# A change to a kernel

A Trainium2 kernel in raw Bass. Each change is traced through the code before it is run; then its result is given, and at the end why.

## The inputs

From the reference program:

~~~python
D_MODEL = 1024
BATCH = 1
SEQ = 512
DEPTH = 1
MEM_LEN = 256
HG_HEADS = 4
HG_KEY_DIM = 128
HG_VAL_DIM = 128
HG_KW = HG_HEADS * HG_KEY_DIM
HG_VW = HG_HEADS * HG_VAL_DIM
HG_CHUNK = 64
ATT_Q_HEADS = 8
ATT_KV_HEADS = 2
ATT_GROUP = ATT_Q_HEADS // ATT_KV_HEADS
ATT_HEAD_DIM = 64
ATT_QW = ATT_Q_HEADS * ATT_HEAD_DIM
ATT_KVW = ATT_KV_HEADS * ATT_HEAD_DIM
WINDOW = 128
ATT_BLOCK = 128
ROPE_THETA = 500000.0
ROT_DIM = ATT_HEAD_DIM // 4
MEM_HEADS = 4
MEM_HEAD_DIM = D_MODEL // MEM_HEADS
D_FF = 2816
CONV_WIDTH = 3
NORM_EPS = 1e-6
IN_SPLITS = (HG_KW, HG_KW, HG_KW, HG_VW, HG_VW, ATT_QW, ATT_KVW, ATT_KVW, D_MODEL, D_MODEL)
IN_COLS = sum(IN_SPLITS)
SPLIT_IDX = [int(c) for c in np.cumsum(IN_SPLITS)[:-1]]
DEPTH_2 = 2
N_EVEN = (DEPTH_2 + 1) // 2
N_ODD = DEPTH_2 // 2
POOL_WINDOWS = (2, 4, 8, 16)
POOL_GROUPS = len(POOL_WINDOWS)
POOL_DIM = D_MODEL // 2
POOL_GROUP_DIM = POOL_DIM // POOL_GROUPS
MLA_HEADS = 8
QK_NOPE_DIM = D_MODEL // 16
Q_BLOCK = 128
def setup_inputs(seed=0):
    out = dict(first_inputs(seed))
    for name, value in second_inputs(seed + 1).items():
        if name != "x":
            out[name + "_2"] = value
    return out
def setup_inputs(seed=0):
    import zlib
    import numpy as np
    out = dict(_drawn_inputs(seed))
    spreads = {}
    factors = {'norm_mix': 3.517,
     'hg_norm': 5.359,
     'attn_sink': 64.0,
     'norm_mem': 8.0,
     'norm_mem_kv': 8.0,
     'norm_ffn': 2.682,
     'conv_b': 7.71,
     'a_q_a_norm_2': 8.0,
     'a_kv_a_norm_2': 5.766,
     'a_q_head_norm_2': 8.0,
     'a_k_head_norm_2': 8.0,
     'ffn2_norm_2': 7.688,
     'a_pool_scale_2': 7.448}
    for name, (base, spread) in spreads.items():
        noise = np.random.default_rng([zlib.crc32(name.encode()), seed]).standard_normal(out[name].shape)
        drawn = base * np.exp(spread * noise) if base else spread * noise
        out[name] = __import__('jax').numpy.asarray(drawn.astype(out[name].dtype))
    for name, factor in factors.items():
        out[name] = (out[name] * factor).astype(out[name].dtype)
    return out
~~~

## The kernel

This version passes the check below. Parts that the changes do not touch are left out, as marked.

~~~python
from contextlib import ExitStack
import numpy as np
import concourse.bass as bass
from concourse import mybir
F32 = mybir.dt.float32
F32R = mybir.dt.float32r
U8 = mybir.dt.uint8
I32 = mybir.dt.int32
ALU = mybir.AluOpType
ACT = mybir.ActivationFunctionType
AX = mybir.AxisListType
P = 128
S = 512
# ... lines 14 to 18 left out
HEADS = 4
HK = 128
BLK = S // P
WIN_HEADS, WIN_KV, WIN_D = 8, 2, 64
WIN_TILES = WIN_HEADS // 2
# ... lines 24 to 69 left out
def row(tensor, i):
    if isinstance(i, int):
        return tensor[:, i, :]
    return tensor[:, bass.ds(i, 1), :].rearrange("p a n -> p (a n)")
# ... lines 74 to 79 left out
def build(nc, stream, x_in, mem_in, pos_in, par_in, const_in, out):
    ctx = ExitStack()
    with ctx:
# ... lines 83 to 87 left out
            return at[0] - nbytes
        def place(name, offset, shape, dt=F32):
            return nc.alloc_sbuf_tensor_at(name, shape, dt, offset=offset)
        H_AT, XH_AT, XL_AT = take(KT * TILE), take(KT * TILE), take(KT * TILE)
        W_AT = [take(4 * CW) for _ in range(6)]
        HID = take(2 * FT * TILE)
        TMP = take(2 * 4 * (S + 8) + 2 * TILE)
        def hid(tile):
            return HID + TILE * tile
        h = place("h", H_AT, [P, KT, S])
        x_hi = place("x_hi", XH_AT, [P, KT, S], F32R)
        x_lo = place("x_lo", XL_AT, [P, KT, S], F32R)
        stage = [place(f"stage{i}", W_AT[i], [P, CW]) for i in range(2)]
        w_hi = [place(f"w_hi{i}", W_AT[2 + i], [P, CW], F32R) for i in range(2)]
        w_lo = [place(f"w_lo{i}", W_AT[4 + i], [P, CW], F32R) for i in range(2)]
        gate_b = place("gate_b", TMP, [P, 2, S + 8])
        up_b = place("up_b", TMP + 2 * 4 * (S + 8), [P, 2, S])
        rstd = place("rstd", take(TILE), [P, S])
        ssum = place("ssum", take(TILE), [P, S])
        sq = place("sq", take(TILE), [P, S])
        par = place("par", take(4 * NPAR), [P, NPAR])
        const2 = place("const2", take(4 * 2 * P), [P, 2 * P])
        ident, ones = const2[:, 0:P], const2[:, P:2 * P]
        small = place("small", take(4 * 64), [P, 64])
        ls_mask = place("ls_mask", take(7 * P), [P, 7, P], U8)
        ROPE = take(2 * TILE)
        rope_c = place("rope_c", ROPE, [P, S])
        rope_s = place("rope_s", ROPE + TILE, [P, S])
        assert at[0] <= 229344
        f_hi = place("f_hi", HID, [P, FT, S], F32R)
        f_lo = place("f_lo", hid(FT), [P, FT, S], F32R)
        qf = place("qf", hid(0), [P, 12, S])
        v_nat = place("v_nat", hid(12), [P, BLK, HEADS * HK])
        g_silu = place("g_silu", hid(16), [P, HEADS, S])
        late = place("late", hid(4), [P, 4, S])
        late_att = place("late_att", hid(8), [P, 4, S])
        rec_hi = place("rec_hi", hid(26), [P, HEADS, S], F32R)
        rec_lo = place("rec_lo", hid(30), [P, HEADS, S], F32R)
        att_hi = place("att_hi", hid(34), [P, WIN_TILES, S], F32R)
        att_lo = place("att_lo", hid(38), [P, WIN_TILES, S], F32R)
        mrg_hi = place("mrg_hi", hid(12), [P, KT, S], F32R)
        mrg_lo = place("mrg_lo", hid(0), [P, KT, S], F32R)
        QQ = [place(f"QQ{e}", hid(20 if e == 0 else 34), [P, 2, S]) for e in range(2)]
        KK = [place(f"KK{e}", hid(22 if e == 0 else 36), [P, 2, S]) for e in range(2)]
        TA = [place(f"TA{e}", hid(24 if e == 0 else 38), [P, 2, S // 2]) for e in range(2)]
        TB = [place(f"TB{e}", hid(25 if e == 0 else 39), [P, 2, S // 4]) for e in range(2)]
        KC = [sq, ssum]
        A = [place(f"A{e}", hid(40) if e == 0 else TMP, [P, BLK, S]) for e in range(2)]
        qa = place("qa", hid(0), [P, WIN_TILES, S])
        k_f = place("k_f", TMP, [P, S])
        w_s = [place(f"w_s{e}", XH_AT + 3 * e * TILE, [P, 3, S]) for e in range(2)]
# ... lines 139 to 145 stand in the diff
        k_z = [place(f"k_z{p}", hid(17 + p), [P, S]) for p in range(2)]
        pos_i = place("pos_i", hid(34), [P, S], I32)
        ang = place("ang", hid(35), [P, S])
        turns = place("turns", hid(36), [P, S])
        mask_f = place("mask_f", hid(38), [P, 7, P])
        sq8 = place("sq8", hid(0), [P, KT, S])
        r_diag = place("r_diag", hid(42), [P, BLK, P])
        sq_b = place("sq_b", ROPE, [P, 2, S])
        both_sum = up_b[:, 0, :]
        r_col = small[:, 48:52]
        mem_raw = place("mem_raw", XH_AT + 12 * TILE, [P, KT, MEM])
        mem_hi = place("mem_hi", hid(20), [P, KT, MEM], F32R)
        mem_lo2 = [place("mem_lo0", hid(24), [P, KT // 2, MEM], F32R), place("mem_lo1", hid(42), [P, KT // 2, MEM], F32R)]
        mem_r, mem_t = rope_c[:, 0:MEM], rope_s[:, :].rearrange("p (a n) -> p a n", a=2)
        def mem_lo(k):
            return mem_lo2[k // 4][:, k % 4]
        km_hi = place("km_hi", hid(0), [P, KT, MEM], F32R)
        km_lo = place("km_lo", hid(4), [P, KT, MEM], F32R)
        vm_hi = place("vm_hi", hid(8), [P, 2, D], F32R)
        vm_lo = place("vm_lo", hid(12), [P, 2, D], F32R)
        qm = place("qm", ROPE, [P, 2, S])
        qm_hi = [place(f"qm_hi{e}", hid(24 - 8 * e), [P, 2, S], F32R) for e in range(2)]
        qm_lo = [place(f"qm_lo{e}", hid(26 - 8 * e), [P, 2, S], F32R) for e in range(2)]
        m_p = [place(f"m_p{e}", hid(20 + 2 * e), [P, BLK, MEM]) for e in range(2)]
        pm_hi = place("pm_hi", TMP, [P, 2, S], F32R)
        pm_lo = place("pm_lo", TMP + 2 * TILE, [P, 2, S], F32R)
        mo_hi = place("mo_hi", hid(28), [P, KT, S], F32R)
        mo_lo = place("mo_lo", hid(36), [P, KT, S], F32R)
        PAD = 8
        u_p = place("u_p", hid(0), [P, 4, PAD + S])
        lat = place("lat", hid(5), [P, 6, S])
        lat_hi = place("lat_hi", hid(11), [P, 5, S], F32R)
        lat_lo = place("lat_lo", hid(16), [P, 5, S], F32R)
        lat_q2 = place("lat_q2", hid(21), [P, 5, S])
        lat_r = place("lat_r", hid(29), [P, 2, S])
        pl_hi = place("pl_hi", hid(21), [P, 4, S], F32R)
        pl_lo = place("pl_lo", hid(25), [P, 4, S], F32R)
        win = place("win", hid(36), [P, 7, PAD + S])
        cnt = place("cnt", TMP, [P, 4, 16])
        v_mla = place("v_mla", hid(29), [P, BLK, MLA_HEADS * MLA_V])
        t5 = place("t5", hid(31), [P, S])
        pc2 = place("pc2", hid(33), [P, 2 * P + 224])
        causal, twice, sel = pc2[:, 0:P], pc2[:, P:2 * P], pc2[:, 2 * P:2 * P + 224]
        rope = place("rope", ROPE, [P, S])
        ident_r, causal_r = place("ident_r", ROPE + TILE, [P, P], F32R), place("causal_r", ROPE + TILE + 4 * P, [P, P], F32R)
        cat_hi = [place("cat_hi0", hid(36), [P, 4, S], F32R), place("cat_hi1", hid(20), [P, 4, S], F32R)]
        cat_lo = [place("cat_lo0", hid(40), [P, 4, S], F32R), place("cat_lo1", hid(25), [P, 4, S], F32R)]
        q_h = place("q_h", XH_AT, [P, MLA_HEADS, S])
        k_h = place("k_h", XL_AT, [P, MLA_HEADS, S])
        hd_q = [place(f"hd_q{e}", hid(tile), [P, S]) for e, tile in enumerate((34, 35, 8, 9))]
        hd_r, rq = sq, rstd[:, 0:4 * MLA_HEADS]
# ... lines 197 to 228 left out
        ls_o, ls_sq, ls_ss, ls_std, ls_norm, ls_hi, rec_ready = (sem("ls_o"), sem("ls_sq"), sem("ls_ss"), sem("ls_std"),
                                                                 sem("ls_norm"), sem("ls_hi"), sem("rec_ready"))
        const_landed, wa_const_ready, kv_done, rot_step = (
            sem("const_landed"), sem("wa_const_ready"), sem("kv_done"), sem("rot_step"))
# ... lines 233 to 240 left out
            sem("mem_landed"), sem("mem_sq_ready"), sem("mem_stat"), sem("mem_std"), sem("mem_n"), sem("mem_hi_ready"), sem("mem_ready"))
        mem_kv, qm_hi_ready, qm_ready, pm_hi_ready = (
            sem("mem_kv"), sem("qm_hi_ready"), sem("qm_ready"), sem("pm_hi_ready"))
        ma_scores, ma_max, ma_exp, ma_den, ma_p, ma_turned, ma_pT, ma_o, ma_hi, mo_ready = (
            sem("ma_scores"), sem("ma_max"), sem("ma_exp"), sem("ma_den"), sem("ma_p"), sem("ma_turned"), sem("ma_pT"),
            sem("ma_o"), sem("ma_hi"), sem("mo_ready"))
        rope2_landed, lat_sq, lat_stat, lat_std, lat_recip, lat_n, lat_hi_ready, lat_ready = (
            sem("rope2_landed"), sem("lat_sq"), sem("lat_stat"), sem("lat_std"), sem("lat_recip"), sem("lat_n"), sem("lat_hi_ready"), sem("lat_ready"))
        pool_scaled = sem("pool_scaled")
        u_pad, pool_step, pl_hi_ready, pl_ready, mla_tile, cat0_hi, cat0_ready = (
            sem("u_pad"), sem("pool_step"), sem("pl_hi_ready"), sem("pl_ready"), sem("mla_tile"), sem("cat0_hi"), sem("cat0_ready"))
        mla_const, t5_ready, kr_sum, kr_copied = sem("mla_const"), sem("t5_ready"), sem("kr_sum"), sem("kr_copied")
        hd_sq, hd_stat, hd_std, hd_rstd = sem("hd_sq"), sem("hd_stat"), sem("hd_std"), sem("hd_rstd")
        rq_turned = sem("rq_turned")
        hd_rhi_ready, hd_rsplit, la_spread, la_norm = sem("hd_rhi_ready"), sem("hd_rsplit"), sem("la_spread"), sem("la_norm")
        la_scores, la_max, la_exp, la_den, la_turned, la_pT, la_pT_act, la_o, la_ot, la_back, la_hi, cat1_ready = (
            sem("la_scores"), sem("la_max"), sem("la_exp"), sem("la_den"), sem("la_turned"), sem("la_pT"), sem("la_pT_act"),
            sem("la_o"), sem("la_ot"), sem("la_back"), sem("la_hi"), sem("cat1_ready"))
        cu_pad, cu_ready, cv_step, cz_ready, cc_hi_ready, cc_ready = (
            sem("cu_pad"), sem("cu_ready"), sem("cv_step"), sem("cz_ready"), sem("cc_hi_ready"), sem("cc_ready"))
        out_done = sem("out_done")
        def pc(name, i, n=1):
            k = COL[name] + i
            return par[:, k:k + n] if isinstance(k, int) else par[:, bass.ds(k, n)]
        def cc(name, n):
            return const_in[:, CCOL[name]:CCOL[name] + n]
        UPS = {f"up{i}": i for i in range(5)}
        FOLLOWED = {
            "mix_out": "norm_mem", "mem_o": "norm_ffn", "down0": "both", "down1": "mix_0",
            "a_out": "ffn2_0", "down2": "ffn1_1", "down3": "mix_1", "c_out": "ffn2_1", "down4": None}
        SCALE = {"mix_out": 1.0, "mem_o": 1.0, "down0": 1.0, "down1": 0.5, "a_out": 1.0, "down2": 0.5, "down3": 0.5,
                 "c_out": 1.0, "down4": 0.5}
        XR0, _n = {}, 0
        for name in RESIDUALS:
            XR0[name] = KT + _n
            _n += KT if FOLLOWED[name] else 0
        STATS = ["mix_out", "mem_o", "down0", "renorm", "down1", "a_out", "down2", "down3", "c_out"]
        NS0 = {name: 1 + i for i, name in enumerate(STATS)}
        MLA_LAST = [7, 12, 19]
        def mla_done(engine, i):
            if i in MLA_LAST:
                engine.wait_ge(chunk_done, C0["mla"] + MLA_LAST.index(i) + 1)
            else:
                engine.wait_ge(mla_tile, i + 1 - sum(m < i for m in MLA_LAST))
        SCORE_BANKS = [[3], [2, 0], [1]]
        KEY_SQUARE = [0, 2, 3, 1]
        SPREAD_AT = {2: [0, 1], 3: [2, 3], 4: [4], 5: [5], 6: [6], 7: [7]}
        CAUSAL_AT = {4: (0, 0), 3: (1, 0), 1: (1, 3 * P), 2: (2, 0)}
        TURNED_AT = {0: (2, 0), 1: (0, 0), 2: (1, 0), 3: (2, 2 * P)}
        TURNED_OF = {b: range(max(b - 1, 0), min(b + 2, BLK)) for b in range(BLK)}
        WINDOW_BANKS = [[2, 3, 4], [0, 1, 5]]
# ... lines 292 to 298 stand in the diff
            if j < 2:
                return h[:, 4 * j:4 * j + 2, :], h[:, 4 * j + 2:4 * j + 4, :]
            return late[:, 2 * j - 4:2 * j - 2, :], late_att[:, 2 * j - 4:2 * j - 2, :]
        def gate_home(it, i):
            return gates(2 * it + i // 2)[i % 2]
        def ls_level(it, level, e):
            w = 1 << (level - 1)
            odd, even = (TA[e], S // 2), (TB[e], S // 4)
            new, old = (odd, even) if level % 2 else (even, odd)
            base, pitch = (rows(qf, it * 4 + (2 * e + 4), 2), S) if w == 1 else (old[0][:, :, :], old[1])
            return w, S // (2 * w), base, pitch, new
        def walk(engine, n, body, first=0):
            with engine.Fori(first, n) as it:
                body(it)
        block = ctx.enter_context(nc.Block())
        @block.sync
        def _(sp):
            def load(c, slot):
                src = stream[c] if isinstance(c, int) else stream[bass.ds(c, 1)].rearrange("a p n -> p (a n)")
                sp.dma_start(stage[slot][:, :], src).then_inc(landed[slot], 16)
            for i in range(4):
                at = slice(i * S, (i + 1) * S)
                sp.dma_start(h[:, 2 * i:2 * i + 2, :], x_in[:, 2 * i:2 * i + 2, :]).then_inc(x_landed[i], 16)
                sp.dma_start(stage[0][:, at], stream[0][:, at]).then_inc(x_landed[i], 16)
            load(1, 1)
            def two(i):
                for s in range(2):
                    sp.wait_ge(lo_ready, i * 2 + s - 1)
                    load(i * 2 + s, s)
            walk(sp, CHUNKS // 2, two, 1)
            if CHUNKS % 2:
                sp.wait_ge(lo_ready, CHUNKS - 2)
                load(CHUNKS - 1, (CHUNKS - 1) % 2)
            for m in range(KT):
                sp.wait_ge(acc_evac, T0["down4"] + m + 1)
                sp.dma_start(out[:, m, :], h[:, m, :]).then_inc(out_done, 16)
            sp.wait_ge(out_done, 16 * KT)
        @block.scalar
        def _(act):
            def split_hi(c):
                n, reg = c
                if isinstance(reg, int) and n + reg >= CHUNKS:
                    return
                slot = n % 2
                act.wait_ge(landed[slot], reg * 8 + 16 * (n // 2 + slot))
                if n >= 2:
                    act.wait_ge(chunk_done, reg + (n - 1))
                act.activation(w_hi[slot][:, :], stage[slot][:, :], ACT.Copy).then_inc(hi_ready, 1)
            def stat(n, bias_scale=1.0 / D):
                act.wait_ge(stat_done, n + 1)
                act.activation(ssum[:, :], ps[:, 4, :], ACT.Sqrt, bias=pc("eps", 0), scale=bias_scale).then_inc(std_ready, 1)
            def residual(name):
# ... lines 351 to 353 left out
                def step(it):
                    for pair in range(2):
                        for k in range(per // 2):
                            split_hi((c0 + 2 + pair * (per // 2) + k, it * per))
                        for e in range(2):
                            m = 2 * pair + e
                            if gain:
                                act.wait_ge(acc_evac, it * 4 + t0 + m + 1)
                                act.activation(row(x_hi, it * 4 + m), row(h, it * 4 + m), ACT.Copy,
                                               scale=pc(gain, it * 4 + m)).then_inc(x_hi_ready, 1)
                            if name == "down0":
                                act.wait_ge(both_ss, past(it * 4 + m))
                                act.activation(sq_b[:, e, :], row(h, it * 4 + m), ACT.Square,
# ... lines 367 to 372 left out
            def up(name):
                c0, t0, f0, conv = C0[name], T0[name], FT * UPS[name], name == "up0"
                def step(it):
# ... lines 376 to 384 left out
                    for e in range(2):
                        act.wait_ge(prod_ready, it * 2 + f0 + e + 1)
                        act.activation(row(f_hi, it * 2 + e), up_b[:, e, :], ACT.Copy).then_inc(f_hi_ready, 1)
# ... lines 388 to 426 left out
            def ls_tail(it):
# ... lines 428 to 473 left out
                for e in range(2):
                    act.wait_ge(ls_norm, it * 8 + 4 * e + 4)
                    act.activation(row(rec_hi, it * 2 + e), TA[e][:, :, :].rearrange("p a n -> p (a n)"), ACT.Copy).then_inc(ls_hi, 1)
# ... lines 477 to 499 left out
            act.wait_ge(rot_step, 3 * (ROTATED.index("k") + 1))
            act.activation(k_z[1][:, :], k_f[:, :], ACT.Copy, scale=pc("kv_half", 1)).then_inc(k_padded, 1)
# ... lines 502 to 504 left out
            for v in range(WIN_HEADS):
# ... lines 506 to 508 left out
                if v == 0:
                    act.wait_ge(va_turned, 1)
                    act.activation(va[:, :, :], ps[:, 6, :].rearrange("p (a n) -> p a n", a=BLK), ACT.Copy).then_inc(va_ready, 1)
# ... lines 512 to 700 left out
            def conv_mix(it):
                for j in range(2):
                    for k in range(3):
                        split_hi((c0 + 2 + 3 * j + k, it * 6))
                    for e in range(2):
                        act.wait_ge(cz_ready, it * 4 + 2 * j + e + 1)
                        act.activation(row(cc_hi, it * 4 + 2 * j + e), cv[:, e, :], ACT.Copy).then_inc(cc_hi_ready, 1)
# ... lines 708 to 713 left out
        def _(dve):
            for at_start in (rec_ready, mo_ready, mrg_ready, f_ready):
                dve.sem_inc(at_start, 1)
            def split_lo(c):
# ... lines 718 to 722 left out
                dve.tensor_tensor(w_lo[slot][:, :], stage[slot][:, :], w_hi[slot][:, :].bitcast(F32),
                                  ALU.subtract).then_inc(lo_ready, 1)
# ... lines 725 to 728 left out
            def residual(name):
# ... lines 730 to 732 left out
                def step(it):
                    for pair in range(2):
# ... lines 735 to 739 left out
                        for e in range(2):
                            m = 2 * pair + e
                            hm = row(h, it * 4 + m)
# ... lines 743 to 746 left out
                        for e in range(2):
                            m = 2 * pair + e
                            if gain:
                                dve.wait_ge(x_hi_ready, it * 4 + (r0 + m + 1))
                                dve.scalar_tensor_tensor(row(x_lo, it * 4 + m), row(h, it * 4 + m), pc(gain, it * 4 + m),
                                                         row(x_hi, it * 4 + m).bitcast(F32), ALU.mult, ALU.subtract).then_inc(x_ready, 1)
# ... lines 753 to 757 left out
            def up(name):
                c0, t0, f0, conv = C0[name], T0[name], FT * UPS[name], name == "up0"
                def step(it):
# ... lines 761 to 781 left out
                    for e in range(2):
                        dve.wait_ge(f_hi_ready, it * 2 + (f0 + e + 1))
                        dve.tensor_tensor(row(f_lo, it * 2 + e), up_b[:, e, :], row(f_hi, it * 2 + e).bitcast(F32), ALU.subtract).then_inc(f_ready, 1)
                walk(dve, FT // 2, step)
            def first_piece(c, i):
                at = slice(i * S, (i + 1) * S)
                dve.wait_ge(hi_ready if i == 3 else first_hi, c + 1 if i == 3 else 3 * c + i + 1)
                dve.tensor_tensor(w_lo[c][:, at], stage[c][:, at], w_hi[c][:, at].bitcast(F32),
                                  ALU.subtract).then_inc(lo_ready if i == 3 else first_lo, 1)
            dve.wait_ge(par_landed, 32)
            for i in range(4):
                for k in range(2 * i, 2 * i + 2):
                    dve.wait_ge(x_hi_ready, k + 1)
                    dve.scalar_tensor_tensor(x_lo[:, k, :], h[:, k, :], pc("norm_mix", k), x_hi[:, k, :].bitcast(F32),
                                             ALU.mult, ALU.subtract).then_inc(x_ready, 1)
# ... lines 797 to 814 left out
            link(dve.tensor_tensor(lb, a0, t8, ALU.subtract), lb_step)
            dve.tensor_tensor(om, a1, t8, ALU.subtract).then_inc(lb_step, 1)
# ... lines 817 to 826 left out
            dve.wait_ge(lb_exp, 2)
            link(dve.tensor_tensor(t8, lb, om, ALU.add), lb_step)
            link(dve.reciprocal(t8, t8), lb_step)
            link(dve.tensor_tensor(lb, lb, t8, ALU.mult), lb_step)
            link(dve.tensor_scalar(om, lb, -1.0, 1.0, ALU.mult, ALU.add), lb_step)
            def qf_step(it):
                for j in range(2):
                    dve.wait_ge(chunk_done, it * 2 + (c0 + j + 1))
                    for e in range(2):
                        dve.tensor_tensor(row(qf, it * 4 + 2 * j + e), ps[:, (t0 + 2 * j + e) % 4, :], rstd[:, :], ALU.mult).then_inc(acc_evac, 1)
                    split_lo((c0 + j + 2, it * 2))
            walk(dve, 3, qf_step, 1)
            dve.tensor_tensor(r_diag[:, :, :], rstd[:, :].rearrange("p (a n) -> p a n", a=BLK), free(ident, 0, [[0, BLK], [1, P]]),
                              ALU.mult).then_inc(r_col_step, 1)
            dve.wait_ge(r_col_step, 1)
            dve.tensor_reduce(r_col, r_diag[:, :, :], AX.X, ALU.add).then_inc(r_col_step, 1)
            two_pi = 2.0 * np.pi
            p1 = 6.28125
            p2 = float(np.float32(np.round((two_pi - p1) * 2.0 ** 22) / 2.0 ** 22))
            p3 = float(np.float32(two_pi - p1 - p2))
            big = 1.5 * 2.0 ** 23
            top = 3.1415925
            dve.wait_ge(mask_landed, 16)
            link(dve.tensor_copy(ls_mask[:, :, :], mask_f[:, :, :]), lb_step)
            dve.wait_ge(pos_landed, 16)
            link(dve.tensor_copy(ang[:, :], pos_i[:, :]), lb_step)
            link(dve.tensor_scalar(ang[:, :], ang[:, :], pc("inv_freq", 0), None, ALU.mult), lb_step)
            link(dve.tensor_scalar(turns[:, :], ang[:, :], 1.0 / two_pi, None, ALU.mult), lb_step)
            link(dve.tensor_scalar(turns[:, :], turns[:, :], big, None, ALU.add), lb_step)
            link(dve.tensor_scalar(turns[:, :], turns[:, :], -big, None, ALU.add), lb_step)
            for part in (p1, p2, p3):
                link(dve.scalar_tensor_tensor(ang[:, :], turns[:, :], -part, ang[:, :], ALU.mult, ALU.add), lb_step)
            link(dve.tensor_scalar(turns[:, :], ang[:, :], float(np.pi / 2), -two_pi, ALU.is_gt, ALU.mult), lb_step)
            link(dve.scalar_tensor_tensor(turns[:, :], ang[:, :], float(np.pi / 2), turns[:, :], ALU.add, ALU.add), lb_step)
            dve.tensor_scalar(ang[:, :], ang[:, :], top, -top, ALU.min, ALU.max).then_inc(trig, 1)
            dve.tensor_scalar(turns[:, :], turns[:, :], top, -top, ALU.min, ALU.max).then_inc(trig, 1)
            dve.wait_ge(r_col_step, 2)
            for j in range(2):
                dve.wait_ge(chunk_done, C0["v"] + j + 1)
                for b in range(BLK):
                    ins = dve.tensor_scalar(v_nat[:, b, j * PAIR:(j + 1) * PAIR],
                                            ps[:, (T0["v"] + 2 * j + b // 2) % 4, (b % 2) * PAIR:(b % 2 + 1) * PAIR],
                                            r_col[:, b:b + 1], HK ** -0.5, ALU.mult, ALU.mult)
                    if b % 2:
                        ins.then_inc(acc_evac, 1)
                split_lo((C0["v"] + j + 2, 0))
                if j == 0:
                    dve.wait_ge(qf_act, 2)
                    for i in range(8):
                        dve.tensor_scalar(qf[:, 4 + i, :], qf[:, 4 + i, :], om[:, i:i + 1], lb[:, i:i + 1], ALU.mult, ALU.add).then_inc(f_ready1, 1)
# ... lines 877 to 887 stand in the diff
                    dve.wait_ge(ls_o, past(it * 2))
                    fb, ff = row(qf, it * 4 + f), row(qf, it * 4 + f + 1)
                    q = row(qf, it * 2 + e)
                    dve.tensor_tensor(QQ[e][:, 0, :], q, fb, ALU.mult)
                    dve.tensor_tensor(QQ[e][:, 1, :], q, ff, ALU.mult)
                    dve.tensor_scalar(KK[e][:, 1, :], ff, -1.0, 1.0, ALU.mult, ALU.add).then_inc(ls_init, 1)
                    dve.tensor_scalar(KK[e][:, 0, :], fb, -1.0, 1.0, ALU.mult, ALU.add).then_inc(ls_init, 1)
                    dve.wait_ge(ls_init, it * 4 + 2 * e + 2)
                    dve.tensor_tensor(A[e][:, 3, :], KK[e][:, 0, :], KK[e][:, 1, :], ALU.add).then_inc(ls_ops, 1)
                def update(level, e):
                    w, nb, base, pitch, (new, npitch) = ls_level(it, level, e)
                    k4 = free(KK[e][:, :, :], w, [[2 * w, nb], [S - w, 2], [1, w]])
                    tk = free(base, 0, [[2, nb], [pitch + 1, 2], [0, w]])
                    dve.wait_ge(ls_scores, it * 2 * LEVELS + (2 * level + e + 1))
                    dve.wait_ge(ls_diag, it * 16 + (min(2 * (level - 1), 14) + e + 1))
                    ins = dve.tensor_tensor(k4, k4, tk, ALU.mult)
                    if w < S // 4:
                        a = free(base, 0, [[pitch, 2], [2, nb]])
                        b = free(base, 1, [[pitch, 2], [2, nb]])
                        ins = dve.tensor_tensor(free(new[:, :, :], 0, [[npitch, 2], [1, nb]]), a, b, ALU.mult)
                    ins.then_inc(ls_ops, 1)
                for e in range(2):
                    init(e)
                c, t = C0["gla"] + 6 * it, T0["gla"] + 12 * it
                dve.wait_ge(chunk_done, c + 1)
                for e in range(2):
                    dve.tensor_tensor(row(g_silu, it * 2 + e), ps[:, (t + e) % 4, :], rstd[:, :], ALU.mult).then_inc(acc_evac, 1)
                split_lo((c + 2, 0))
                def gate_out(i):
                    dve.wait_ge(chunk_done, c + 2 + i)
                    b = (t + 2 + 2 * i) % 4
                    dve.tensor_tensor(gate_home(it, i), ps[:, b:b + 2, :], free(rstd[:, :], 0, [[0, 2], [1, S]]), ALU.mult).then_inc(acc_evac, 2)
                for level in range(9):
                    for e in range(2):
                        a_diag = free(A[e][:, :, :], 0, [[S + P, BLK], [1, P]])
                        bank = 4 + 2 * e + level % 2
                        s4 = ps[:, bank, :].rearrange("p (a n) -> p a n", a=BLK)
                        if level == 0:
                            dve.wait_ge(ls_scores, it * 2 * LEVELS + (e + 1))
                            dve.tensor_tensor(a_diag, s4, free(ident, 0, [[0, BLK], [1, P]]), ALU.mult).then_inc(ls_diag, 1)
                            continue
                        update(level, e)
                        if level < 8:
                            dve.copy_predicated(a_diag, free(ls_mask[:, level - 1, :], 0, [[0, BLK], [1, P]]), s4).then_inc(ls_diag, 1)
                        if level % 2 == 0 and e == 0:
                            gate_out(level // 2 - 1)
                    if level and level % 2 == 0:
                        split_lo((c + 2 + level // 2, 0))
                for e in range(2):
                    o = TA[e][:, :, :].rearrange("p a n -> p (a n)")
                    r = KK[e][:, 1, :]
                    dve.wait_ge(ls_std, it * 2 + e + 1)
                    dve.reciprocal(r, r).then_inc(ls_norm, 1)
                    dve.wait_ge(ls_norm, it * 8 + 4 * e + 1)
                    dve.tensor_tensor(o, ps[:, 5 + 2 * e, :], r, ALU.mult).then_inc(ls_norm, 1)
                    dve.wait_ge(ls_norm, it * 8 + 4 * e + 2)
                    dve.tensor_scalar(o, o, pc("hg_norm", it * 2 + e), None, ALU.mult).then_inc(ls_norm, 1)
                    dve.wait_ge(ls_norm, it * 8 + 4 * e + 3)
                    dve.wait_ge(g_ready, it + 1)
                    dve.tensor_tensor(o, o, row(g_silu, it * 2 + e), ALU.mult).then_inc(ls_norm, 1)
                dve.wait_ge(chunk_done, c + 6)
                for e in range(2):
# ... lines 950 to 956 stand in the diff
                dve.wait_ge(rope1_ready, 3)
                if i:
                    dve.wait_ge(rot_step, 3 * i)
                for low, high in ((0, WIN_D), (WIN_D, 0)):
                    ins = dve.tensor_tensor(rot_t[low:low + WIN_D, :], target[high:high + WIN_D, :], rope_s[high:high + WIN_D, :], ALU.mult)
                ins.then_inc(rot_step, 1)
            def turned_by(i, target):
                dve.wait_ge(rot_step, 3 * i + 1)
                dve.tensor_tensor(target, target, rope_c[:, :], ALU.mult).then_inc(rot_step, 1)
                dve.wait_ge(rot_step, 3 * i + 2)
                dve.tensor_tensor(target, target, rot_t[:, :], ALU.add).then_inc(rot_step, 1)
            def rotate(i, target):
                partners(i, target)
                turned_by(i, target)
            def maxima(v):
                j, p = v // 2, v % 2
                mx, nm = small[:, 56 + 4 * p:60 + 4 * p], small[:, 4 * p:4 * p + 4]
                for bank, blocks in enumerate(WINDOW_ORDER):
                    dve.wait_ge(wa_scores, 3 * v + bank + 1)
                    for n in blocks:
                        b, c = WINDOW_AT[n]
                        w = len(WINDOW_OF[n]) * P
                        ins = dve.tensor_reduce(mx[:, n:n + 1], ps[:, WINDOW_BANKS[p][b], c:c + w], AX.X, ALU.max)
                ins.then_inc(wa_max, 1)
                dve.wait_ge(wa_max, 2 * v + 1)
                dve.tensor_scalar(nm, mx, pc("sink", j + 4 * p), -1.0, ALU.max, ALU.mult).then_inc(wa_max, 1)
            def denominators(v):
                p = v % 2
                d, es, rd = small[:, 8 + 4 * p:12 + 4 * p], small[:, 16 + 4 * p:20 + 4 * p], small[:, 24 + 4 * p:28 + 4 * p]
                dve.wait_ge(wa_exp, v + 1)
                if v >= 2:
                    dve.wait_ge(wa_ot, v - 1)
                dve.tensor_tensor(rd, d, es, ALU.add).then_inc(wa_den, 1)
                dve.wait_ge(wa_den, 2 * v + 1)
                dve.reciprocal(rd, rd).then_inc(wa_den, 1)
            def turned(v):
                p = v % 2
                b0 = WINDOW_BANKS[p][0]
                dve.wait_ge(wa_turned, v + 1)
                dve.tensor_copy(w_pT[p][:, 0:2, 0:384], ps[:, b0:b0 + 2, 0:384]).then_inc(wa_pT, 1)
            def out_divided(v):
                j, p = v // 2, v % 2
                half = slice(WIN_D * p, WIN_D * (p + 1))
                dve.wait_ge(wa_o, v + 1)
                dve.wait_ge(wa_den, 2 * v + 2)
                dve.tensor_tensor(w_o[j % 2][:, :, half], ps[:, 6, :].rearrange("p (a n) -> p a n", a=BLK)[:, :, half],
                                  free(small[:, 24 + 4 * p:28 + 4 * p], 0, [[1, BLK], [0, WIN_D]]), ALU.mult).then_inc(wa_ot, 1)
            def out_lo(j):
                dve.wait_ge(wa_hi, j + 1)
# ... lines 1006 to 1020 stand in the diff
            for v in range(WIN_HEADS):
                denominators(v)
                turned(v)
                if v:
# ... lines 1025 to 1031 stand in the diff
                if v in (0, 2):
# ... lines 1033 to 1038 stand in the diff
            out_lo(3)
            def mem_normed(k):
                if k >= 2:
                    dve.wait_ge(mem_ready, k - 1)
                dve.scalar_tensor_tensor(mem_t[:, k % 2, :], mem_raw[:, k, :], pc("norm_mem_kv", k), mem_r, ALU.mult, ALU.mult).then_inc(mem_n, 1)
            def mem_rest(k):
                dve.wait_ge(mem_hi_ready, k + 1)
                dve.tensor_tensor(mem_lo(k), mem_t[:, k % 2, :], mem_hi[:, k, :].bitcast(F32), ALU.subtract).then_inc(mem_ready, 1)
            c0, t0 = C0["merge"], T0["merge"]
            for i, (j, side) in enumerate(BRANCHES):
                gate = gates(j)
                if side == 0:
                    dve.wait_ge(branch_done, j + 1)
                else:
                    dve.wait_ge(chunk_done, c0 + j + 1)
                dve.wait_ge(gate_sig, 1 if j < 2 else 2)
                for e in range(2):
                    dve.tensor_tensor(gate[side][:, e, :], gate[side][:, e, :], ps[:, (t0 + 2 * i + e) % 4, :], ALU.mult).then_inc(acc_evac, 1)
                if side == 1:
                    split_lo((c0 + j + 2, 0))
                    for e in range(2):
                        dve.wait_ge(acc_evac, t0 + 2 * i + e + 1)
                        dve.tensor_tensor(gate[1][:, e, :], gate[1][:, e, :], gate[0][:, e, :], ALU.add).then_inc(mrg_sum, 1)
                    for e in range(2):
                        dve.wait_ge(mrg_hi_ready, 2 * j + e + 1)
                        dve.tensor_tensor(mrg_lo[:, 2 * j + e, :], gate[1][:, e, :], mrg_hi[:, 2 * j + e, :].bitcast(F32), ALU.subtract).then_inc(mrg_ready, 1)
            dve.wait_ge(mem_std, 1)
            dve.reciprocal(mem_r, mem_r).then_inc(mem_std, 1)
            dve.wait_ge(mem_std, 2)
            mem_normed(0)
            for k in range(KT):
                if k + 1 < KT:
                    mem_normed(k + 1)
                mem_rest(k)
            dve.wait_ge(x_back, 32)
            residual("mix_out")
            def mem_chunks(name, to, hi):
                c0, t0, n0 = C0[name], T0[name], 0 if name == "mem_k" else 4
                def step(it):
                    for j in range(2):
                        b = (t0 + 2 * j) % 4
                        i = it * 2 + j
                        dve.wait_ge(mem_kv, i + n0 + 1)
                        dve.wait_ge(chunk_done, i + (c0 + 1))
                        dve.tensor_tensor(to(i), ps[:, b:b + 2, 0:MEM], hi(i).bitcast(F32), ALU.subtract).then_inc(acc_evac, 2)
                        split_lo((c0 + j + 2, it * 2))
                walk(dve, 2, step)
            mem_chunks("mem_k", lambda i: rows(km_lo, i * 2, 2), lambda i: rows(km_hi, i * 2, 2))
            mem_chunks("mem_v", lambda i: vm_lo[:, :, bass.ds(i * PAIR, PAIR)], lambda i: vm_hi[:, :, bass.ds(i * PAIR, PAIR)])
            norm_rstd(NS0["mix_out"])
            c2, t2 = C0["mem_q"], T0["mem_q"]
# ... lines 1090 to 1095 left out
            def q_rest(u):
                dve.wait_ge(acc_evac, t2 + 2 * u + 2)
                dve.wait_ge(qm_hi_ready, u + 1)
                dve.tensor_tensor(qm_lo[u % 2][:, :, :], qm[:, :, :], qm_hi[u % 2][:, :, :].bitcast(F32), ALU.subtract).then_inc(qm_ready, 1)
# ... lines 1100 to 1116 left out
            for u in range(MEM_HEADS):
# ... lines 1118 to 1121 left out
                dve.tensor_tensor(pm_lo[:, :, :], ps[:, 6:8, :], pm_hi[:, :, :].bitcast(F32), ALU.subtract).then_inc(ma_pT, 1)
# ... lines 1123 to 1127 left out
                for d in range(2):
                    dve.tensor_tensor(mo_lo[:, 2 * u + d, :], ps[:, 6 + d, :], mo_hi[:, 2 * u + d, :].bitcast(F32),
                                      ALU.subtract).then_inc(mo_ready, 1)
# ... lines 1131 to 1166 left out
            def lat_rest(n, i):
                dve.wait_ge(lat_hi_ready, n + 1)
                dve.tensor_tensor(lat_lo[:, i, :], lat[:, i, :], lat_hi[:, i, :].bitcast(F32), ALU.subtract).then_inc(lat_ready, 1)
# ... lines 1170 to 1216 left out
            dve.tensor_tensor(hd_rlo[:, :], hd_r[:, :], hd_rhi[:, :].bitcast(F32), ALU.subtract).then_inc(hd_rsplit, 1)
# ... lines 1218 to 1220 left out
            for i in range(2, 8):
# ... lines 1222 to 1224 left out
                if i == 5:
                    for g in range(4):
                        dve.wait_ge(pl_hi_ready, g + 1)
                        dve.tensor_tensor(pl_lo[:, g, :], u_p[:, g, PAD:PAD + S], pl_hi[:, g, :].bitcast(F32), ALU.subtract).then_inc(pl_ready, 1)
# ... lines 1229 to 1266 left out
            def out_lo(pair):
                dve.wait_ge(la_hi, pair + 1)
                dve.tensor_tensor(cat_lo[1][:, pair, :], ps[:, 7, :], cat_hi[1][:, pair, :].bitcast(F32), ALU.subtract).then_inc(cat1_ready, 1)
            maxima(0)
            maxima(1)
            for v in range(MLA_HEADS):
# ... lines 1273 to 1276 left out
                if 2 <= v < 6:
                    dve.wait_ge(cat0_hi, v - 1)
                    dve.tensor_tensor(cat_lo[0][:, v - 2, :], u_p[:, v - 2, PAD:PAD + S], cat_hi[0][:, v - 2, :].bitcast(F32), ALU.subtract).then_inc(cat0_ready, 1)
# ... lines 1280 to 1311 left out
            def conv_mix(it):
                for j in range(2):
# ... lines 1314 to 1321 left out
                    for e in range(2):
                        f = it * 4 + 2 * j + e
                        dve.wait_ge(cc_hi_ready, it * 4 + 2 * j + e + 1)
                        dve.tensor_tensor(row(cc_lo, f), cv[:, e, :], row(cc_hi, f).bitcast(F32), ALU.subtract).then_inc(cc_ready, 1)
# ... lines 1326 to 1331 left out
        def _(pool):
            def sums(name):
# ... lines 1334 to 1341 left out
                def own(m):
                    pool.wait_ge(acc_evac, m + (T0[name] + 1))
                    pool.wait_ge(ss_ready, m + (base + 1))
                    pool.tensor_tensor(sq[:, :], row(h, m), row(h, m), ALU.mult).then_inc(sq_ready, 1)
# ... lines 1346 to 1370 left out
            def ls_copies(it):
                for e in range(2):
                    pool.wait_ge(ls_o, past(it * 2))
                    pool.tensor_copy(A[e][:, 2, :], row(qf, it * 2 + e)).then_inc(ls_q, 1)
# ... lines 1375 to 1431 left out
            for g in range(4):
# ... lines 1433 to 1435 left out
                pool.tensor_tensor(u, b, u, ALU.subtract).then_inc(pool_step, 1)
# ... lines 1437 to 1456 left out
        def _(pe):
# ... lines 1458 to 1626 left out
            def scores(v):
# ... lines 1628 to 1634 left out
                if v % 2 == 0:
                    pe.wait_ge(rot_step, 3 * (ROTATED.index(f"q{j}") + 1))
                for b, blocks in enumerate(WINDOW_ORDER):
# ... lines 1638 to 1640 left out
                    for n in blocks:
                        _, at = WINDOW_AT[n]
                        k0, w = WINDOW_OF[n][0] * P, len(WINDOW_OF[n]) * P
                        mm = pe.matmul(ps[:, bank, at:at + w], qa[:, j, n * P:(n + 1) * P], k_z[p][:, k0:k0 + w], start=(b < 2), stop=(n == 3))
# ... lines 1645 to 1657 left out
            def values(v):
# ... lines 1659 to 1666 left out
                for n in range(BLK):
                    for b in WINDOW_OF[n]:
                        at_bank, at = TURNED_AT[b]
                        at += (n - TURNED_OF[b][0]) * P
                        mm = pe.matmul(ps[:, 6, n * P + WIN_D * p:n * P + WIN_D * (p + 1)], w_pT[p][:, at_bank, at:at + P], va[:, b, half],
# ... lines 1672 to 1682 left out
            def branch(i, tiles=range(4)):
                j, side = BRANCHES[i]
                c, t = C0["merge"] + j, T0["merge"] + 2 * i
                hi, lo = (rec_hi, rec_lo) if side == 0 else (att_hi, att_lo)
                begin(c, t, 2)
                if i == 0:
                    pe.wait_ge(rec_ready, past(HEADS))
# ... lines 1690 to 1698 left out
            for v in range(WIN_HEADS):
                turn(v)
                if v == 0:
                    pe.wait_ge(acc_evac, T0["merge"])
                    for b in range(BLK):
                        mm = pe.transpose(ps[:, 6, b * P:(b + 1) * P], v_f[:, b * P:(b + 1) * P], ident)
# ... lines 1705 to 2006 left out
def _paired():
    p, d = np.divmod(np.arange(P), WIN_D)
    rot, rest = WIN_D // 8, WIN_D // 2 - WIN_D // 8
    row = np.where(d < 2 * rot, d // rot * WIN_D + p * rot + d % rot,
                   (d - 2 * rot) // rest * WIN_D + 2 * rot + p * rest + (d - 2 * rot) % rest)
    return np.argsort(row)
# ... lines 2013 to 2141 left out
~~~

## The check

Each version is built for the chip and then run in the instruction-level simulator with its race detector on. The run must end, and the outputs must be finite and agree with the reference within bounds. A version can fail by a data race, a semaphore race, a deadlock, NaN or inf, wrong values, a read of memory that it has not written, or a refusal by the build. The simulator fills memory that was never written with NaN and refuses most reads of bytes that still belong to an earlier tile.

## Change 1, to the kernel above

~~~diff
--- before.py
+++ after.py
@@ -139,7 +139,7 @@
         w_pT = [place(f"w_pT{e}", XH_AT + (6 + 3 * e) * TILE, [P, 3, S]) for e in range(2)]
         w_o = [place(f"w_o{e}", TMP + (1 + e) * TILE, [P, BLK, P]) for e in range(2)]
         rot_t = place("rot_t", hid(23), [P, S])
-        v_f, va = place("v_f", hid(24), [P, S]), place("va", hid(14), [P, BLK, P])
+        v_f, va = place("v_f", hid(19), [P, S]), place("va", hid(14), [P, BLK, P])
         band = place("band", hid(12), [P, 384])
         wa_const_r = place("wa_const_r", hid(15), [P, 6 * P], F32R)
         band_r, eye_r = wa_const_r[:, 0:640], wa_const_r[:, 640:768]
@@ -292,7 +292,7 @@
         WINDOW_AT = {1: (0, 0), 2: (1, 0), 0: (2, 0), 3: (2, 2 * P)}
         WINDOW_OF = TURNED_OF
         WINDOW_ORDER = [[1], [2], [0, 3]]
-        ROTATED = ["q0", "q1", "k", "q2", "q3"]
+        ROTATED = ["q0", "k", "q1", "q2", "q3"]
         LEVELS = 10
         BRANCHES = [(0, 0), (1, 0), (0, 1), (1, 1), (2, 0), (2, 1), (3, 0), (3, 1)]
         def gates(j):
@@ -877,11 +877,10 @@
             dve.wait_ge(rope1_ready, 2)
             dve.tensor_scalar(rope_s[:, :], rope_s[:, :], pc("rot_sign", 0), None, ALU.mult).then_inc(rope1_ready, 1)
             dve.wait_ge(f_ready1, 8)
-            def recurrent_lo(it):
-                for e in range(2):
-                    dve.wait_ge(ls_hi, it * 2 + e + 1)
-                    dve.tensor_tensor(row(rec_lo, it * 2 + e), TA[e][:, :, :].rearrange("p a n -> p (a n)"),
-                                      row(rec_hi, it * 2 + e).bitcast(F32), ALU.subtract).then_inc(rec_ready, 1)
+            def recurrent_lo(it, e):
+                dve.wait_ge(ls_hi, it * 2 + e + 1)
+                dve.tensor_tensor(row(rec_lo, it * 2 + e), TA[e][:, :, :].rearrange("p a n -> p (a n)"),
+                                  row(rec_hi, it * 2 + e).bitcast(F32), ALU.subtract).then_inc(rec_ready, 1)
             def ls_heads(it):
                 def init(e):
                     f = 2 * e + 4
@@ -950,7 +949,8 @@
                     dve.tensor_tensor(row(qa, it * 2 + e), ps[:, (t + 10 + e) % 4, :], rstd[:, :], ALU.mult).then_inc(acc_evac, 1)
                 if it == 0:
                     split_lo((c + 7, 0))
-                    recurrent_lo(it)
+                    for e in range(2):
+                        recurrent_lo(it, e)
             ls_heads(0)
             ls_heads(1)
             def partners(i, target):
@@ -1006,15 +1006,14 @@
                 dve.tensor_tensor(att_lo[:, j, :], ps[:, 7, :], att_hi[:, j, :].bitcast(F32), ALU.subtract).then_inc(att_ready, 1)
             t0 = T0["kv_a"]
             rotate(0, qa[:, 0, :])
-            rotate(1, qa[:, 1, :])
             dve.wait_ge(kv_done, 1)
             dve.scalar_tensor_tensor(k_f[:, :], ps[:, t0 % 4, :], WIN_D ** -0.5, rstd[:, :], ALU.mult, ALU.mult).then_inc(acc_evac, 1)
             dve.wait_ge(acc_evac, t0 + 1)
-            rotate(2, k_f[:, :])
-            dve.wait_ge(rot_step, 9)
+            rotate(1, k_f[:, :])
+            dve.wait_ge(rot_step, 6)
             dve.tensor_scalar(k_z[0][:, :], k_f[:, :], pc("kv_half", 0), None, ALU.mult).then_inc(k_padded, 1)
-            recurrent_lo(1)
             maxima(0)
+            rotate(2, qa[:, 1, :])
             maxima(1)
             dve.wait_ge(chunk_done, C0["kv_a"] + 1)
             dve.tensor_tensor(v_f[:, :], ps[:, 7, :], rstd[:, :], ALU.mult).then_inc(acc_evac, 1)
@@ -1025,7 +1024,7 @@
                     out_divided(v - 1)
                 if v == 4:
                     split_lo((C0["kv_a"] + 1, 0))
-                if v == 5:
+                if v == 6:
                     split_lo((C0["kv_a"] + 2, 0))
                 if v + 2 < WIN_HEADS:
                     maxima(v + 2)
@@ -1033,6 +1032,8 @@
                     partners(3 + v // 2, qa[:, 2 + v // 2, :])
                 if v in (1, 3):
                     turned_by(3 + v // 2, qa[:, 2 + v // 2, :])
+                if v in (1, 2):
+                    recurrent_lo(1, v - 1)
                 if v >= 3 and v % 2:
                     out_lo(v // 2 - 1)
             out_divided(WIN_HEADS - 1)
~~~

### Trace

Step 1, the hunks in order.
- `v_f` moves from `hid(24)` to `hid(19)`: [P,512] fp32, one TILE of 2048 bytes.
- `ROTATED` becomes q0, k, q1, q2, q3. It feeds the thresholds on `rot_step`.
- `recurrent_lo` takes `e` and handles one head per call: `ls_hi`, `TA[e]`, `rec_hi`, `rec_lo`, `rec_ready`.
- `ls_heads(0)` calls it for e = 0 and 1.
- `k_f` rotates at index 1, `qa[:, 1]` at index 2 after `maxima(0)`. The wait before `k_z[0]` goes from 9 to 6. `recurrent_lo(1)` leaves this place.
- `split_lo` of chunk kv_a+2 moves from v = 5 to v = 6.
- `recurrent_lo(1, v - 1)` runs at v = 1 and v = 2.

Step 2, the bytes of `hid(19)`. `g_silu` covers hid 16 to 19, `k_z` hid 17 and 18, `wa_const_r` 3072 bytes from hid 15 (so half of hid 16), `va` hid 14, and `QQ[0]`/`mem_hi` start at hid 20. Earlier owner: `g_silu` row 3, read by DVE in `tensor_tensor(o, o, row(g_silu, it * 2 + e), ...)` at it = 1, e = 1. That read follows `wait_ge(g_ready, 2)`, so the write of the other engine into the row is ordered before it. The new write of `v_f` is on DVE, many instructions later. In between, DVE waits on its own `rot_step` increments (3, 6), so the reader in its strict FIFO has finished. Other readers of row 3 would be in left-out lines; none is printed.

Step 3, later owners of hid 19. `mrg_hi` spans hid 12 to 19, and its row 7 is hid 19. Can it be written while PE still transposes `v_f`? It follows `mrg_sum` of j = 3, which DVE issues after `out_lo(3)`. The transposes run at PE's v = 0, and `va`, their product, feeds every `values(v)` whose output DVE has consumed by then. `wa_o` closes it. `qm_lo[1]` is later still.

Step 4, does `TA` survive until v = 1 and 2? `TA[0]` is one TILE at hid 24. Its old overwriter was `v_f`, which has moved away. The next printed one is `mem_lo0` (hid 24, 25), written in `mem_rest` after the merge. `rot_t` is hid 23 and `TB[0]` hid 25. `TA[1]` is hid 38, which is also `att_lo` row 0. DVE writes that row in `out_lo(0)` at v = 3. `recurrent_lo(1, 1)` runs at v = 2 and stands earlier on the same queue, with `denominators(3)` between and its waits on `wa_den`. `att_hi` is hid 34 to 37, so the ACT writes miss hid 38. `rec_lo` rows 2 and 3 are hid 32 and 33, which no printed tile of this phase shares.

Step 5, `rec_hi` before its read. `wait_ge(ls_hi, it * 2 + e + 1)` gives 3 for (1,0) and 4 for (1,1). ACT increments `ls_hi` once per e and per it, after `ls_norm` reaches 12 and 16. The chain does not depend on the window phase. The thresholds of `recurrent_lo(0, e)` remain 1 and 2.

Step 6, `rot_step` by hand. `rotate(0)`: 1, 2, 3. `rotate(1, k_f)`: `partners` waits 3, then 4, 5, 6. Then `wait_ge(rot_step, 6)` and `k_z[0]`. ACT's wait for `k_z[1]` is 3*(1+1) = 6, the finished `k_f`. `rotate(2, qa1)`: 7, 8, 9, and PE's wait for q1 at v = 2 is 9. `partners(3)` at v = 0 waits 9; `turned_by(3)` at v = 1 brings 12; index 4 at v = 2 and 3 brings 15. PE's waits for q2 and q3 are 12 and 15. All increments come from DVE, in order.

Step 7, `rot_t` reuse. Each `partners(i)` waits for 3*i, the end of the previous add that reads `rot_t`. The swap of k and q1 keeps this.

Step 8, is `k_f` too early? It is now written after `rotate(0)` only. `A[1]` sits at TMP and was read by PE for the o product. DVE's `wait_ge(ls_std, 4)` comes after that product's statistic, and `kv_done` 1 supplies the data. PE's kv_a chunk needs its low half, split at it = 1, level 8 (c+6 = gla+12 = kv_a), already past. No wait of PE on q1 is involved.

Step 9, does `maxima(0)` before q1's rotation block? It waits `wa_scores` 1, 2, 3, products of q0 (`rot_step` 3) and `k_z[0]`. Both come before. `scores(2)` needs 9, and DVE reaches it after `maxima(0)` alone. `maxima(1)` uses j = 0 too. If PE issued `scores(2)` after `turn(0)`, 9 would still be reached, and `maxima(1)` needs only `scores(1)`.

Step 10, can the late `rec_ready` deadlock? `branch(0)` waits for it: one initial increment plus four makes 5, complete at DVE's v = 2. `branch(0)` multiplies chunk merge+0, taken as kv_a+1, whose low half DVE splits at v = 4 in both versions. So `branch(0)` could never finish before v = 4, and PE is in order. A wait met at v = 2 adds no cycle.

Step 11, the split of kv_a+2 at v = 6. Before it, DVE needs `wa_turned` 7 and `wa_o` 6, that is `turn(6)` and `values(5)` on PE. Could `branch(1)` stand ahead of these? The call site is left out, but the banks decide much. Branch results sit in `(t0 + 2 * i + e) % 4`, held until DVE's merge after `out_divided(7)`. `WINDOW_BANKS` gives even heads 2, 3, 4 and odd heads 0, 1, 5, with v = 6 and v = 7 last. Branches 0 and 1 together hold all four of banks 0 to 3, so the later of them can start only once `turned(7)` has emptied 0 and 1, or after a branch that had to wait for that. If branch 0 takes 2, 3, branch 1 takes 0, 1 and follows DVE's v = 7. If reversed, branch 0 itself follows v = 7. Either way the split at v = 6 comes first. `values(5)` also precedes the reuse of `w_pT[1]` by `turned(7)`.

Step 12, the SP and ACT side of that move. The load of kv_a+3 waits only for the split of kv_a+1 (v = 4, unchanged). The load of kv_a+4 waits for the moved split, but ACT cannot split it before later merge chunks finish. The order of splits, kv_a+1 then kv_a+2, stays, so `lo_ready` keeps its meaning.

Step 13, operands and numerics. The new calls use the same operand forms, all fp32 in SBUF on DVE, starting at partition 0. The arithmetic is unchanged.

Step 14, weighing. No fault is met. The riskiest new accesses are the `TA[1]` read at v = 2, closed by the wait on `wa_den` in `denominators(3)`, which stands between it and `if v >= 3 and v % 2: out_lo(...)` on the same queue, and the split at v = 6, closed by the bank occupancy up to v = 7. What remains is the unseen PE and ACT placement of branch and split calls. The forecast is a pass.

Verdict before the run: it passes the check (chance of passing: 87 in 100).

### Result

The version passed the check. It also gave the right result on a Trainium2 chip.

## Why change 1 passed

A near version read memory that it had not written, or went out of bounds:

~~~text
RuntimeError: Attempt to read data for sbuf tensor TA0_86 (id: 43) accessed memory that's potentially conflicting with
  - v_f_101 (line 90, 
~~~

From that version to this one:

~~~diff
--- before.py
+++ after.py
@@ -140,5 +140,5 @@
         w_o = [place(f"w_o{e}", TMP + (1 + e) * TILE, [P, BLK, P]) for e in range(2)]
         rot_t = place("rot_t", hid(23), [P, S])
-        v_f, va = place("v_f", hid(24), [P, S]), place("va", hid(14), [P, BLK, P])
+        v_f, va = place("v_f", hid(19), [P, S]), place("va", hid(14), [P, BLK, P])
         band = place("band", hid(12), [P, 384])
         wa_const_r = place("wa_const_r", hid(15), [P, 6 * P], F32R)
@@ -878,9 +878,8 @@
             dve.tensor_scalar(rope_s[:, :], rope_s[:, :], pc("rot_sign", 0), None, ALU.mult).then_inc(rope1_ready, 1)
             dve.wait_ge(f_ready1, 8)
-            def recurrent_lo(it):
-                for e in range(2):
-                    dve.wait_ge(ls_hi, it * 2 + e + 1)
-                    dve.tensor_tensor(row(rec_lo, it * 2 + e), TA[e][:, :, :].rearrange("p a n -> p (a n)"),
-                                      row(rec_hi, it * 2 + e).bitcast(F32), ALU.subtract).then_inc(rec_ready, 1)
+            def recurrent_lo(it, e):
+                dve.wait_ge(ls_hi, it * 2 + e + 1)
+                dve.tensor_tensor(row(rec_lo, it * 2 + e), TA[e][:, :, :].rearrange("p a n -> p (a n)"),
+                                  row(rec_hi, it * 2 + e).bitcast(F32), ALU.subtract).then_inc(rec_ready, 1)
             def ls_heads(it):
                 def init(e):
@@ -951,5 +950,6 @@
                 if it == 0:
                     split_lo((c + 7, 0))
-                    recurrent_lo(it)
+                    for e in range(2):
+                        recurrent_lo(it, e)
             ls_heads(0)
             ls_heads(1)
@@ -1025,6 +1025,4 @@
                 if v == 4:
                     split_lo((C0["kv_a"] + 1, 0))
-                if v == 5:
-                    recurrent_lo(1)
                 if v == 6:
                     split_lo((C0["kv_a"] + 2, 0))
@@ -1035,4 +1033,6 @@
                 if v in (1, 3):
                     turned_by(3 + v // 2, qa[:, 2 + v // 2, :])
+                if v in (1, 2):
+                    recurrent_lo(1, v - 1)
                 if v >= 3 and v % 2:
                     out_lo(v // 2 - 1)
~~~

`recurrent_lo(1, e)` subtracts `rec_hi` from `TA[e]`. The change delays that read past `dve.tensor_tensor(v_f[:, :], ps[:, 7, :], rstd[:, :], ALU.mult)`. The code's placement decides the case: the last reader of a home must precede its next writer.

`TA[0]` is at `hid(24)`. In the near version `v_f` stood there too, and `recurrent_lo(1)` ran at `v == 5`, after `v_f` was written. The message names exactly that pair, `TA0` and `v_f`. The kernel before the change was safe with the same address, because `recurrent_lo(1)` stood ahead of `maxima(0)` and the `v_f` write. Here `place("v_f", hid(19), [P, S])` removes the overlap. Its old tenant, `g_silu` row 3, is last read on the printed lines in `ls_heads(1)`.

`TA[1]` at `hid(38)` shares bytes with `att_lo` row 0. `out_lo(0)` writes that row at v = 3. `if v in (1, 2): recurrent_lo(1, v - 1)` reads `TA[1]` at v = 2, earlier on the same DVE queue. The near version read it at v = 5, after that write. Its message stops at `TA0`, so this second conflict was not run.

The trace in hindsight. The forecast was right. Step 4 decided it: it names `v_f` as the old overwriter of `TA[0]` and places `out_lo(0)` at v = 3, after the `TA[1]` read at v = 2.

Step 13 is false: "all fp32 in SBUF on DVE, starting at partition 0". `rec_lo` and `rec_hi` are F32R tiles, the latter read through `.bitcast(F32)`. The moved `partners` calls also use partitions 64 to 127, with both inputs starting at the same one, and the moved `maxima` read PSUM.

The recounts of `rot_step` (6, 9, 12, 15), `ls_hi` (3, 4), `ls_norm` (12, 16), `wa_turned` 7 and `wa_o` 6 hold.

Steps 10 and 11 rested on left-out lines: merge taken as kv_a+1, and the branch call sites. The pass settles that neither the late `rec_ready` nor the split at v = 6 deadlocks.

To carry over. When a read of a buffer is delayed in a kernel with hand-placed addresses, list every tile at those bytes and check that each later writer now comes after the read. Do it for each copy separately, since `TA[0]` and `TA[1]` have different next tenants.
